# A change to a kernel

A Trainium2 kernel in raw Bass for eight cores. Each change is traced through the code before it is run; then its result is given, and at the end why.

## The inputs

From the reference program:

~~~python
D_MODEL = 1024
BATCH = 8
SEQ = 2048
DEPTH = 2
CHUNK = 64
N_MEM = 256
EPS = 1e-6
N_SUBLAYER_NORMS = 6
GDN_HEADS = 4
GDN_DK = 128
GDN_DV = 128
GDN_QK = GDN_HEADS * GDN_DK
GDN_VW = GDN_HEADS * GDN_DV
GDN_QKV = 2 * GDN_QK + GDN_VW
CONV_W = 4
MLA_HEADS = 4
MLA_Q_RANK = 256
MLA_KV_RANK = 256
MLA_NOPE = 128
MLA_ROPE = 64
MLA_V = 128
MLA_VW = MLA_HEADS * MLA_V
MLA_SCALE = (MLA_NOPE + MLA_ROPE) ** -0.5
ROPE_BASE = 10000.0
Q_BLOCK = 128
E_SECTIONS = (GDN_QKV, GDN_VW, GDN_HEADS, GDN_HEADS, MLA_Q_RANK, MLA_KV_RANK, MLA_ROPE)
E_IN = GDN_QKV + GDN_VW + 2 * GDN_HEADS + MLA_Q_RANK + MLA_KV_RANK + MLA_ROPE
E_MIX = GDN_VW + MLA_VW
LRU_WIDTH = D_MODEL
LRU_BLOCKS = 4
LRU_BW = LRU_WIDTH // LRU_BLOCKS
LRU_C = 8.0
XA_HEADS = 4
XA_HD = D_MODEL // XA_HEADS
D_FF = ((8 * D_MODEL + 3 * 256 - 1) // (3 * 256)) * 256
N_EVEN = (DEPTH + 1) // 2
N_ODD = DEPTH // 2
def setup_inputs(seed: int = 0) -> dict:
    key = jax.random.key(seed)
    ks = list(jax.random.split(key, 40))
    f32 = jnp.float32
    def nrm(shape, fan_in):
        return jax.random.normal(ks.pop(), shape, f32) * (fan_in ** -0.5)
    def gain(shape):
        return 1.0 + 0.05 * jax.random.normal(ks.pop(), shape, f32)
    def small(shape):
        return 0.01 * jax.random.normal(ks.pop(), shape, f32)
    x = jax.random.normal(ks.pop(), (BATCH, SEQ, D_MODEL), f32)
    mem = jax.random.normal(ks.pop(), (BATCH, N_MEM, D_MODEL), f32)
    offset = jax.random.randint(ks.pop(), (BATCH, 1), 0, 64, dtype=jnp.int32) * CHUNK
    positions = (offset + jnp.arange(SEQ, dtype=jnp.int32)[None, :]).astype(jnp.int32)
    e_a_log = jnp.log(jax.random.uniform(ks.pop(), (N_EVEN, GDN_HEADS), f32, 1.0, 16.0))
    dt = jnp.exp(jax.random.uniform(ks.pop(), (N_EVEN, GDN_HEADS), f32,
                                    math.log(1e-3), math.log(1e-1)))
    e_dt_bias = dt + jnp.log(-jnp.expm1(-dt))
    a0 = jax.random.uniform(ks.pop(), (N_ODD, LRU_WIDTH), f32, 0.9, 0.999)
    o_a_param = jnp.log(a0) - jnp.log1p(-a0)
    return {
        "x": x,
        "mem": mem,
        "positions": positions,
        "norm_gains": gain((DEPTH, N_SUBLAYER_NORMS, D_MODEL)),
        "mem_norm": gain((D_MODEL,)),
        "e_w_in": nrm((N_EVEN, D_MODEL, E_IN), D_MODEL),
        "e_conv_w": nrm((N_EVEN, CONV_W, GDN_QKV), CONV_W),
        "e_a_log": e_a_log,
        "e_dt_bias": e_dt_bias,
        "e_o_norm": gain((N_EVEN, GDN_DV)),
        "e_q_norm": gain((N_EVEN, MLA_Q_RANK)),
        "e_kv_norm": gain((N_EVEN, MLA_KV_RANK)),
        "e_w_uq": nrm((N_EVEN, MLA_Q_RANK, MLA_HEADS * (MLA_NOPE + MLA_ROPE)), MLA_Q_RANK),
        "e_w_ukv": nrm((N_EVEN, MLA_KV_RANK, MLA_HEADS * (MLA_NOPE + MLA_V)), MLA_KV_RANK),
        "e_w_out": nrm((N_EVEN, E_MIX, D_MODEL), E_MIX),
        "o_w_in": nrm((N_ODD, D_MODEL, 2 * LRU_WIDTH), D_MODEL),
        "o_conv_w": nrm((N_ODD, CONV_W, LRU_WIDTH), CONV_W),
        "o_conv_b": small((N_ODD, LRU_WIDTH)),
        "o_gate_a_w": nrm((N_ODD, LRU_BLOCKS, LRU_BW, LRU_BW), LRU_BW),
        "o_gate_a_b": small((N_ODD, LRU_WIDTH)),
        "o_gate_x_w": nrm((N_ODD, LRU_BLOCKS, LRU_BW, LRU_BW), LRU_BW),
        "o_gate_x_b": small((N_ODD, LRU_WIDTH)),
        "o_a_param": o_a_param,
        "o_w_out": nrm((N_ODD, LRU_WIDTH, D_MODEL), LRU_WIDTH),
        "xa_wq": nrm((DEPTH, D_MODEL, D_MODEL), D_MODEL),
        "xa_wkv": nrm((DEPTH, D_MODEL, 2 * D_MODEL), D_MODEL),
        "xa_wo": nrm((DEPTH, D_MODEL, D_MODEL), D_MODEL),
        "ffn_w_in": nrm((DEPTH, D_MODEL, 2 * D_FF), D_MODEL),
        "ffn_w_out": nrm((DEPTH, D_FF, D_MODEL), D_FF),
    }
~~~

## The kernel

This version passes the check below. Parts that the changes do not touch are left out, as marked.

~~~python
import numpy as np
import ml_dtypes
import concourse.bass as bass
import concourse.mybir as mybir
from concourse.bass_utils import run_bass_kernel_spmd
F32 = mybir.dt.float32
BF16 = mybir.dt.bfloat16
I32 = mybir.dt.int32
AF = mybir.ActivationFunctionType
ALU = mybir.AluOpType
AX = mybir.AxisListType
SIZE = {F32: 4, BF16: 2, I32: 4}
T = 2048
# ... lines 14 to 19 left out
SB_LO = 16512
SB_HI = 229344
PI = float(np.pi)
class Sig:
    def __init__(self, sem, known):
        self.sem = sem
# ... lines 26 to 28 left out
    def up(self, *event, by=1):
        self.n += by
        self.counts[event] = self.n
        return by
    def at(self, *event):
        return 1 if self.known is None else self.known[event]
class Sems:
# ... lines 36 to 38 left out
        self.all = {}
    def __call__(self, name):
        if name not in self.all:
            known = None if self.plan is None else self.plan[name]
            self.all[name] = Sig(self.nc.alloc_semaphore(name), known)
# ... lines 44 to 46 left out
class Map:
    def __init__(self, nc, lo=SB_LO, hi=SB_HI, tag=""):
        self.nc = nc
        self.top = lo
        self.hi = hi
        self.tag = tag
        self.n = 0
    def tile(self, name, shape, dtype, parts=128):
        size = SIZE[dtype]
        for s in shape:
            size *= s
        off = (self.top + 63) // 64 * 64
        assert off + size <= self.hi, "SBUF is full at " + name
        self.top = off + size
        self.n += 1
        t = self.nc.alloc_sbuf_tensor_at("%s_%s%d" % (name, self.tag, self.n), [parts] + list(shape), dtype, offset=off)
        return t[tuple(slice(None) for _ in range(len(shape) + 1))]
# ... lines 64 to 80 left out
def lay_out(nc, plan):
    k = K()
    k.nc = nc
    k.S = Sems(nc, plan)
# ... lines 85 to 92 left out
    k.ident = m.tile("ident", (128,), BF16)
# ... lines 94 to 103 left out
    k.ones_bf = m.tile("ones_bf", (128,), BF16)
    mix = m.top
    k.c_qnT = m.tile("c_qnT", (2, T), BF16)
    k.c_kvnT = m.tile("c_kvnT", (2, T), BF16)
    k.ka = m.tile("ka", (T,), BF16)
    k.cos = m.tile("cos", (T,), F32)
    k.sin = m.tile("sin", (T,), F32)
    k.rank_cols = m.tile("rank_cols", (2, 2), F32)
    core = m.top
    k.qkvT = m.tile("qkvT", (12, T), BF16)
    k.zs = m.tile("zs", (16, 512), BF16)
    k.abraw = m.tile("abraw", (16, 8), F32)
    k.ssq = m.tile("ssq", (16, 8), F32)
    k.invf = m.tile("invf", (1,), F32)
    k.wkr = m.tile("wkr", (8, 64), BF16)
    k.wab = m.tile("wab", (8, 8), BF16)
    k.prev3 = m.tile("prev3", (12, 3), F32)
    k.conv_cols = m.tile("conv_cols", (12, 4), F32)
    mx = Map(nc, SB_LO, SB_LO + 65536, "f")
    k.hT = mx.tile("hT", (8, T), BF16)
    k.xs = [mx.tile("xs", (D,), F32) for _ in range(8)]
    mm_ = Map(nc, k.mix_lo, k.mix_lo + 32768, "g")
    k.wsl = [mm_.tile("wsl", (8, 128), BF16) for _ in range(6)]
    k.xc = [mm_.tile("xc", (1024,), F32) for _ in range(3)]
    k.g_sq = [mm_.tile("gsq", (1024,), BF16) for _ in range(2)]
    k.a_hb = [mm_.tile("hb", (D,), BF16) for _ in range(2)]
    k.a_sq = [k.zs[:, 8 + j, :] for j in range(4)]
    k.rq, k.rkv = [k.zs[:, 12 + 2 * j:14 + 2 * j, :].rearrange("p a b -> p (a b)").bitcast(F32) for j in range(2)]
    k.wz = k.qkvT[:, 4:12, 1024:1536]
    k.wlat = k.qkvT[:, 4:12, 1536:2048]
    k.rt = [k.qkvT[:, j, 1024:2048].bitcast(F32) for j in range(4)]
    k.ang, k.tf = [k.qkvT[:, 4 * j:4 * j + 4, 0:1024].bitcast(F32) for j in range(2)]
    k.ti = k.qkvT[:, 8:12, 0:1024].bitcast(I32)
    k.posi = k.ti
    h4 = (4, 128)
    mx = Map(nc, SB_LO, SB_LO + 65536, "x")
    k.g_all, k.lnb, k.beta_all, k.gc_all, k.egc, k.egl, k.edec, k.bg, k.lrq, k.lrk, k.r1, k.col = [
        mx.tile(name, (16, 4), F32) for name in ("g_all", "lnb", "beta_all", "gc_all", "egc", "egl", "edec", "bg",
                                                 "lrq", "lrk", "r1", "col")]
    k.lr = mx.tile("lr", (16, 8), F32)
    k.alog = mx.tile("alog", (4,), F32)
# ... lines 145 to 162 left out
    k.aqkT, k.kdec, k.vb = [
        [mx.tile(name, h4, BF16) for _ in range(3)] for name in ("aqkT", "kdec", "vb")]
    k.U0, k.Lo, k.kbg, k.TT, k.wT, k.qgT = [
        [mx.tile(name, h4, BF16) for _ in range(2)] for name in ("U0", "Lo", "kbg", "TT", "wT", "qgT")]
# ... lines 167 to 178 left out
    mx = Map(nc, SB_LO, SB_LO + 65536, "q")
# ... lines 180 to 201 left out
    k.mx = [m.tile("mx", (4,), F32) for _ in range(2)]
# ... lines 203 to 216 left out
    k.f_hT = m.tile("hT", (8, 1024), BF16)
# ... lines 218 to 222 left out
    k.r_hT = [m.tile("hT", (8, 1024), BF16) for _ in range(2)]
# ... lines 224 to 238 left out
    k.u_a1, k.u_a2, k.u_a3 = [[m.tile(name, (1024,), F32) for _ in range(2)] for name in ("A1", "A2", "A3")]
# ... lines 240 to 243 left out
def bank(k, b, n=1):
    return k.ps[:, b * 512:(b + n) * 512]
def bank_bf(k, b):
    return k.ps[:, b * 512:(b + 1) * 512].bitcast(BF16)
def mm(pe, out, pairs):
    ins = None
    for i, (a, b) in enumerate(pairs):
        ins = pe.matmul(out, a, b, start=(i == 0), stop=(i == len(pairs) - 1))
    return ins
# ... lines 253 to 260 left out
    act, S = k.nc.scalar, k.S
# ... lines 262 to 270 left out
    act, S = k.nc.scalar, k.S
# ... lines 272 to 280 left out
    act, S = k.nc.scalar, k.S
# ... lines 282 to 285 left out
            S("act_hT").sem, S("act_hT").up(st, t))
def dve_norm(k, st, tiles, hb, gain):
    dve, S = k.nc.vector, k.S
# ... lines 289 to 307 left out
    pe, S = k.nc.tensor, k.S
    pe.wait_ge(S("consts").sem, S("consts").at("all"))
    for i, t in enumerate(tiles):
        pe.wait_ge(S("dve_h").sem, S("dve_h").at(st, t))
        if i >= len(banks):
            pe.wait_ge(S("act_hT").sem, S("act_hT").at(st, tiles[i - len(banks)]))
# ... lines 314 to 318 left out
def sp_gain(k, st, row):
    S = k.S
    k.nc.sync.dma_start(out=k.gain, in_=row.partition_broadcast(128)).then_inc(S("gain_in").sem, S("gain_in").up(st, by=16))
def dve_gain(k, st):
    S = k.S
# ... lines 324 to 327 left out
    act, S = k.nc.scalar, k.S
# ... lines 329 to 342 left out
    dve, S = k.nc.vector, k.S
# ... lines 344 to 348 left out
def pool_post(k, st, i, t, tmp):
    pool, S = k.nc.gpsimd, k.S
    pool.wait_ge(S("dve_post").sem, S("dve_post").at(st, t))
    pool.tensor_tensor(out=k.x[:, t, :], in0=k.x[:, t, :], in1=tmp[i % 2], op=ALU.add).then_inc(
        S("pool_x").sem, S("pool_x").up(st, t))
def pe_out(k, st, src, wout, base):
    pe, S = k.nc.tensor, k.S
    order = list(range(16))
    for i, t in enumerate(order):
# ... lines 358 to 361 left out
        py = bank(k, base + 2 * (i % 2), 2)
        for nb in range(2):
            ins = mm(pe, py[:, nb * 512:(nb + 1) * 512],
                     [(src[t // 8][:, kc, (t % 8) * 128:(t % 8 + 1) * 128], wout(kc, nb)) for kc in range(8)])
# ... lines 366 to 379 left out
def group_bank(c):
    return 2 * (c % 3)
# ... lines 382 to 395 stand in the diff
        sp.dma_start(out=k.xs[t % 8], in_=xv[:, t, :]).then_inc(s.sem, s.up(t, by=16))
    stage_end(k, sp, "sp", "front")
def pool_front(k):
    pool, S, d = k.nc.gpsimd, k.S, k.dram
    w_in = d["e_w_in"][0].rearrange("(kc kp) n -> kp kc n", kp=128)
    g = S("front_pool")
    for name, dst, c0, c1 in (("wlat", k.wlat, 2056, 2568), ("wkr", k.wkr, 2568, 2632), ("wz", k.wz, 1536, 2048),
                              ("wab", k.wab, 2048, 2056)):
        pool.dma_start(out=dst, in_=w_in[:, :, c0:c1]).then_inc(S(name + "_in").sem, S(name + "_in").up(by=16))
# ... lines 405 to 409 left out
    for hf in range(2):
        for tb in (2 * hf, 2 * hf + 1):
            tbs = slice(tb * 512, (tb + 1) * 512)
            pool.wait_ge(S("dve_krope").sem, S("dve_krope").at(tb, 3))
            pool.tensor_tensor(out=k.ka[0:32, tbs], in0=k.rt[0][0:32, :], in1=k.rt[1][0:32, :], op=ALU.subtract
                               ).then_inc(g.sem, g.up("krope", tb, 0))
            pool.tensor_tensor(out=k.ka[32:64, tbs], in0=k.rt[2][32:64, :], in1=k.rt[3][32:64, :], op=ALU.add
                               ).then_inc(g.sem, g.up("krope", tb))
            pool.wait_ge(g.sem, g.n)
        for c in range(12):
            n = hf * 12 + c + 4
            if n < 24:
                pool_group_load(k, n)
            if hf == 0 and c < 8:
                pool_front_rstd(k, 8 + c)
            if 1 <= c <= 8:
                pool_square(k, hf, c - 1)
    stage_end(k, pool, "pool", "front")
def pool_group_load(k, n):
    pool, S = k.nc.gpsimd, k.S
    c = n % 12
    if n >= 6:
        pool.wait_ge(S("front_pe").sem, S("front_pe").at("c", (n - 6) // 12, (n - 6) % 12))
    s = S("wsl%d_in" % (n % 6))
    pool.dma_start(out=k.wsl[n % 6], in_=k.dram["e_w_in"][0].rearrange("(kc kp) n -> kp kc n", kp=128)[
        :, :, c * 128:(c + 1) * 128]).then_inc(s.sem, s.up(n, by=16))
def pool_front_rstd(k, t):
    pool, S = k.nc.gpsimd, k.S
    g = S("front_pool")
    col = k.rs[:, t:t + 1]
    pool.wait_ge(S("act_sumsq").sem, S("act_sumsq").at("front", t))
    pool.tensor_scalar(out=col, in0=k.ss[:, t:t + 1], scalar1=float(D * EPS), scalar2=None, op0=ALU.add).then_inc(
# ... lines 442 to 444 left out
def pool_square(k, hf, c):
    pool, S = k.nc.gpsimd, k.S
    g, e = S("front_pool"), S("front_pe")
    src = k.qkvT[:, c, hf * 1024:(hf + 1) * 1024]
    pool.wait_ge(S("front_act").sem, S("front_act").at("silu", hf, c))
    if c >= 2:
        pool.wait_ge(e.sem, e.at("ss", hf, c - 2))
    elif hf:
        pool.wait_ge(e.sem, e.at("ss", 0, 6 + c))
    pool.tensor_tensor(out=k.g_sq[c % 2], in0=src, in1=src, op=ALU.mult).then_inc(g.sem, g.up("sq", hf, c))
# ... lines 455 to 482 stand in the diff
            tt = hf * 8 + t
            ins = mm(pe, pb[:, t * 8:(t + 1) * 8],
                     [(k.hT[:, kc, tt * 128:(tt + 1) * 128], k.wab[:, kc, :]) for kc in range(8)])
        ins.then_inc(e.sem, e.up("ab", hf))
        for c in range(12):
            n = hf * 12 + c
            pe.wait_ge(S("wsl%d_in" % (n % 6)).sem, S("wsl%d_in" % (n % 6)).at(n))
# ... lines 490 to 496 stand in the diff
                         [(k.wsl[n % 6][:, kc, :], k.hT[:, kc, hf * 1024 + tb * 512:hf * 1024 + (tb + 1) * 512])
                          for kc in range(8)])
            ins.then_inc(e.sem, e.up("c", hf, c))
            if hf == 0 and c < 8:
# ... lines 501 to 507 stand in the diff
    pe.wait_ge(S("dve_h").sem, S("dve_h").at("front", t))
    if t >= 9:
        pe.wait_ge(S("act_hT").sem, S("act_hT").at("front", t - 1))
    elif t == 8:
        pe.wait_ge(S("dve_krope").sem, S("dve_krope").at(1, 3))
    elif t >= 2:
        pe.wait_ge(S("act_hT").sem, S("act_hT").at("front", t - 2))
    for c in range(8):
        ins = pe.transpose(bank_bf(k, b)[:, c * 128:(c + 1) * 128], k.a_hb[t % 2][:, c * 128:(c + 1) * 128], k.ident)
    ins.then_inc(S("pe_hT").sem, S("pe_hT").up("front", t))
def pe_latents(k, tb):
    pe, S = k.nc.tensor, k.S
    v = S("front_dve")
    tbs = slice(tb * 512, (tb + 1) * 512)
# ... lines 522 to 542 stand in the diff
    pe.wait_ge(g.sem, g.at("sq", hf, c))
    for t in range(8):
        o = 64 + t * 8 + c
        ins = pe.matmul(bank(k, 7)[:, o:o + 1], k.g_sq[c % 2][:, t * 128:(t + 1) * 128], k.ones_bf[:, 0:1],
                        start=True, stop=True)
    ins.then_inc(e.sem, e.up("ss", hf, c))
def act_front(k):
    act, S = k.nc.scalar, k.S
    e, a = S("front_pe"), S("front_act")
    act_front_sum(k, 0)
    for t in range(8):
# ... lines 554 to 578 stand in the diff
    act.wait_ge(S("xs%d_in" % (t % 8)).sem, S("xs%d_in" % (t % 8)).at(t))
    if sq.n:
        act.wait_ge(sq.sem, sq.n)
    act.activation(out=k.junk, in_=k.xs[t % 8], func=AF.Square, accum_out=k.ss[:, t:t + 1]).then_inc(
        sq.sem, sq.up("front", t))
def act_front_hT(k, t):
    act, S = k.nc.scalar, k.S
    act.wait_ge(S("pe_hT").sem, S("pe_hT").at("front", t))
# ... lines 587 to 605 stand in the diff
        act.activation(out=dst, in_=dst, func=AF.Exp, scale=-0.5).then_inc(r.sem, r.up(tb, j))
def act_tap(k, hf, c):
    act, S = k.nc.scalar, k.S
    a = S("front_act")
    act.wait_ge(S("front_pe").sem, S("front_pe").at("c", hf, c))
    if (hf, c) >= (0, 3):
        before = (hf, c - 3) if c >= 3 else (0, 9 + c)
        act.wait_ge(a.sem, a.at("silu", *before))
    act.activation(out=k.xc[c % 3], in_=bank(k, group_bank(c), 2), func=AF.Copy, scale=k.conv_cols[:, c, 3:4]
                   ).then_inc(a.sem, a.up("tap", hf, c))
def act_silu(k, hf, c):
    act, S = k.nc.scalar, k.S
    v, a = S("front_dve"), S("front_act")
# ... lines 619 to 621 left out
    act.activation(out=k.qkvT[:, c, hf * 1024:(hf + 1) * 1024], in_=k.xc[c % 3], func=AF.Silu).then_inc(
        a.sem, a.up("silu", hf, c))
def dve_front(k):
    dve, S = k.nc.vector, k.S
# ... lines 626 to 634 stand in the diff
        for c in range(12):
            if hf == 0 and c < 8:
                dve_front_h(k, 8 + c)
            dve_taps(k, hf, c)
        tiles = slice(hf * 8, hf * 8 + 8)
# ... lines 640 to 644 left out
    stage_end(k, dve, "dve", "front")
def dve_front_h(k, t):
    dve, S = k.nc.vector, k.S
    h = S("dve_h")
    dve.wait_ge(S("front_pool").sem, S("front_pool").at("rstd", t))
    if t >= 2:
# ... lines 651 to 665 stand in the diff
        dve.tensor_scalar(out=k.tf, in0=k.ang, scalar1=shift, scalar2=1.0 / (2 * PI), op0=ALU.add,
                          op1=ALU.mult).then_inc(g.sem, g.up(name, 0))
        dve.wait_ge(g.sem, g.n)
        dve.tensor_copy(out=k.ti, in_=k.tf).then_inc(g.sem, g.up(name, 1))
        dve.wait_ge(g.sem, g.n)
        dve.tensor_copy(out=k.tf, in_=k.ti).then_inc(g.sem, g.up(name, 2))
        dve.wait_ge(g.sem, g.n)
        dve.scalar_tensor_tensor(out=k.tf, in0=k.tf, scalar=-2 * PI, in1=k.ang, op0=ALU.mult,
                                 op1=ALU.add).then_inc(g.sem, g.up(name, 3))
        dve.wait_ge(g.sem, g.n)
        dve.tensor_scalar(out=k.tf, in0=k.tf, scalar1=shift, scalar2=3.1415925, op0=ALU.add,
                          op1=ALU.min).then_inc(g.sem, g.up(name, 4))
        dve.wait_ge(g.sem, g.n)
        dve.tensor_scalar(out=k.tf, in0=k.tf, scalar1=-3.1415925, scalar2=None, op0=ALU.max).then_inc(
            g.sem, g.up(name))
# ... lines 681 to 686 stand in the diff
    else:
        dve.wait_ge(S("front_pool").sem, S("front_pool").at("krope", tb - 1))
    dve.wait_ge(S("pe_krope").sem, S("pe_krope").at(tb))
    x1, x2 = bank(k, 6)[0:32, :], bank(k, 6)[32:64, :]
    dve.tensor_tensor(out=k.rt[0][0:32, :], in0=x1, in1=k.cos[0:32, tbs], op=ALU.mult).then_inc(kq.sem, kq.up(tb, 0))
    dve.tensor_tensor(out=k.rt[1][0:32, :], in0=x2, in1=k.sin[32:64, tbs], op=ALU.mult).then_inc(kq.sem, kq.up(tb, 1))
# ... lines 693 to 706 stand in the diff
    X = bank(k, group_bank(c), 2)
    xc = k.xc[c % 3]
    w = k.conv_cols
    dve.wait_ge(S("front_act").sem, S("front_act").at("tap", hf, c))
    for sh in (1, 2, 3):
        if sh > 1:
            dve.wait_ge(v.sem, v.n)
        dve.scalar_tensor_tensor(out=xc[:, sh:], in0=X[:, 0:1024 - sh], scalar=w[:, c, 3 - sh:4 - sh],
                                 in1=xc[:, sh:], op0=ALU.mult, op1=ALU.add).then_inc(v.sem, v.up("tap", sh, hf, c))
    if hf == 0:
        dve.tensor_copy(out=k.prev3[:, c, :], in_=X[:, 1021:1024]).then_inc(v.sem, v.up("conv", hf, c))
    else:
        for j in range(3):
            dve.wait_ge(v.sem, v.n)
            dve.scalar_tensor_tensor(out=xc[:, 0:3 - j], in0=k.prev3[:, c, j:3], scalar=w[:, c, j:j + 1],
                                     in1=xc[:, 0:3 - j], op0=ALU.mult, op1=ALU.add).then_inc(
# ... lines 723 to 732 left out
    ins = None
    for h in range(4):
        ins = pe.matmul(out[:, h, :], lhs[:, h, :], rhs[:, h, :], start=True, stop=True)
    return ins
def turns(pe, out, src, ident):
    ins = None
    for h in range(4):
        ins = pe.transpose(out[:, h, :], src[:, h, :], ident)
# ... lines 741 to 745 left out
def pe_gdn(k):
    pe, S = k.nc.tensor, k.S
    stage_begin(k, pe, "gdn")
    e = S("gdn_pe")
    pe.wait_ge(S("gdn_consts2").sem, S("gdn_consts2").at("all"))
# ... lines 751 to 754 left out
    mm(pe, bank(k, 6)[:, 64:128], [(k.ones_f, flat(k.g_all))]).then_inc(e.sem, e.up("sums"))
# ... lines 756 to 793 left out
    pe, S = k.nc.tensor, k.S
# ... lines 795 to 806 left out
    pe, S = k.nc.tensor, k.S
# ... lines 808 to 810 left out
    pe, S = k.nc.tensor, k.S
# ... lines 812 to 834 left out
    pe, S = k.nc.tensor, k.S
# ... lines 836 to 843 left out
    pe, S = k.nc.tensor, k.S
# ... lines 845 to 849 left out
    pe, S = k.nc.tensor, k.S
# ... lines 851 to 853 left out
    pe, S = k.nc.tensor, k.S
# ... lines 855 to 857 left out
        pe.wait_ge(a.sem, a.at(i - 1, "S"))
# ... lines 859 to 863 left out
        ins = mm(pe, b4(k, 6)[:, h, :], [(k.TT[i % 2][:, h, :], k.vb[i % 3][:, h, :]),
                                         (k.wT[i % 2][:, h, :], k.S_b[:, h, :])])
    ins.then_inc(e.sem, e.up(i, "new"))
def pe_read(k, i):
    pe, S = k.nc.tensor, k.S
# ... lines 869 to 875 left out
        ins = mm(pe, b4(k, 7)[:, h, :], [(k.qgT[i % 2][:, h, :], k.S_b[:, h, :]),
                                         (k.aqkT[i % 3][:, h, :], k.vnew[:, h, :])])
    ins.then_inc(e.sem, e.up(i, "O"))
def pe_outT(k, i):
    pe, S = k.nc.tensor, k.S
# ... lines 881 to 883 left out
    act, S = k.nc.scalar, k.S
# ... lines 885 to 909 left out
    act, S = k.nc.scalar, k.S
# ... lines 911 to 929 left out
        act.wait_ge(v.sem, v.at(r, "S"))
        act.copy(out=k.S_b, in_=k.S_f).then_inc(a.sem, a.up(r, "S"))
# ... lines 932 to 963 left out
    act, S = k.nc.scalar, k.S
# ... lines 965 to 973 left out
        ins = k.nc.scalar.activation(out=out[:, h, :], in_=dt[:, h, :], func=AF.Exp, bias=k.col[:, i, h:h + 1])
    return ins
def act_P(k, i, j):
    act, S = k.nc.scalar, k.S
# ... lines 978 to 980 left out
    act, S = k.nc.scalar, k.S
# ... lines 982 to 988 left out
    dve, S = k.nc.vector, k.S
# ... lines 990 to 1032 left out
def dve_gdn_round(k, p):
    dve, S = k.nc.vector, k.S
# ... lines 1035 to 1071 left out
        dve.wait_ge(a.sem, a.at(r - 1, "S") if r else a.at("egl"))
# ... lines 1073 to 1075 left out
        ins.then_inc(v.sem, v.up(r, "S"))
# ... lines 1077 to 1086 left out
    if there(r):
        zs = k.zs[:, r, :].rearrange("p (h d) -> p h d", d=128)
# ... lines 1089 to 1099 left out
    dve, S = k.nc.vector, k.S
# ... lines 1101 to 1110 left out
    pool, S, d = k.nc.gpsimd, k.S, k.dram
# ... lines 1112 to 1119 left out
    pool, S = k.nc.gpsimd, k.S
# ... lines 1121 to 1158 left out
    sp, S = k.nc.sync, k.S
# ... lines 1160 to 1162 left out
    for t, src in ((k.alog, d["e_a_log"][0]), (k.dtb, d["e_dt_bias"][0])):
        sp.dma_start(out=t, in_=src.partition_broadcast(128)).then_inc(
            S("gdn_consts").sem, S("gdn_consts").up("gates", by=16))
    for name, t in (("triu_f32", k.triu), ("ones_f32", k.ones_f), ("maskA_f32", k.maskA), ("maskS_f32", k.maskS),
                    ("ident_f32", k.ident_f), ("same01_bf", k.same01), ("off01_bf", k.off01)):
        sp.dma_start(out=t, in_=d[name]).then_inc(S("gdn_consts2").sem, S("gdn_consts2").up(name, by=16))
    sp.dma_start(out=k.on_col, in_=d["e_o_norm"][0].rearrange("(p o) -> p o", o=1)).then_inc(
        S("gdn_consts2").sem, S("gdn_consts2").up("all", by=16))
    sp.wait_ge(S("gdn_dve").sem, S("gdn_dve").at("gbT"))
    for w in range(2):
        sp.dma_start(out=k.gates[w], in_=k.gbT[:, w, :]).then_inc(S("gates_out").sem, S("gates_out").up(w, by=16))
# ... lines 1174 to 1183 left out
AUG = 82
# ... lines 1185 to 1222 left out
    sp, S, d = k.nc.sync, k.S, k.dram
    stage_begin(k, sp, "mla")
    for h in range(4):
        sp.dma_start(out=k.qa[h][64:AUG, :], in_=d["qmask_bf"]).then_inc(S("qmask_in").sem, S("qmask_in").up(h, by=16))
# ... lines 1227 to 1235 left out
        sp.dma_start(out=k.x[:, q * 4:(q + 1) * 4, :], in_=xv[:, q * 4:(q + 1) * 4, :]).then_inc(
            S("x_in").sem, S("x_in").up(q, by=16))
    stage_end(k, sp, "sp", "mla")
def pool_mla(k):
    pool, S, d = k.nc.gpsimd, k.S, k.dram
# ... lines 1241 to 1246 left out
    for tb in range(4):
        tbs = slice(tb * 512, (tb + 1) * 512)
# ... lines 1249 to 1255 left out
    what, h, tb = PROJ[n]
    return (k.S("dve_v") if what == "v" else k.S("act_qk")), PROJ[n]
def pe_mla(k):
    pe, S = k.nc.tensor, k.S
    stage_begin(k, pe, "mla")
    pe.wait_ge(S("wu_in").sem, S("wu_in").at("ukv"))
    for tb in range(4):
        tbs = slice(tb * 512, (tb + 1) * 512)
# ... lines 1264 to 1269 left out
    for n, (what, h, tb) in enumerate(PROJ):
        tbs = slice(tb * 512, (tb + 1) * 512)
# ... lines 1272 to 1310 left out
    pe, S = k.nc.tensor, k.S
# ... lines 1312 to 1318 left out
        ins = mm(pe, out[:, c - c0:ce - c0], [(k.qn[h][:, blk], k.kn[h][:, c:ce]),
                                              (k.qa[h][0:AUG, blk], k.ka[0:AUG, c:ce])])
    ins.then_inc(S("pe_top").sem, S("pe_top").up(u, what))
def pe_row(k, u):
    pe, S = k.nc.tensor, k.S
# ... lines 1324 to 1326 left out
        ins = pe.matmul(bank(k, top_bank(u, -1))[0:66, j * 128:(j + 1) * 128], k.mz[:, j, :], k.ident, start=True,
                        stop=True)
# ... lines 1329 to 1334 left out
    pe, S = k.nc.tensor, k.S
# ... lines 1336 to 1347 left out
    pe, S = k.nc.tensor, k.S
# ... lines 1349 to 1359 left out
def act_mla(k):
    act, S = k.nc.scalar, k.S
    stage_begin(k, act, "mla")
    for what, h, tb in PROJ:
# ... lines 1364 to 1366 left out
        dst = k.qn[h] if what == "q" else k.kn[h]
# ... lines 1368 to 1375 left out
    act, S = k.nc.scalar, k.S
# ... lines 1377 to 1384 left out
    act, S = k.nc.scalar, k.S
# ... lines 1386 to 1392 left out
def dve_mla(k):
    dve, S = k.nc.vector, k.S
# ... lines 1395 to 1397 left out
    for tb in range(4):
        tbs = slice(tb * 512, (tb + 1) * 512)
# ... lines 1400 to 1405 left out
    for n, (what, h, tb) in enumerate(PROJ):
# ... lines 1407 to 1423 left out
    dve, S = k.nc.vector, k.S
# ... lines 1425 to 1431 left out
    dve, S = k.nc.vector, k.S
# ... lines 1433 to 1452 left out
    dve, S = k.nc.vector, k.S
# ... lines 1454 to 1459 left out
    pool, S, d = k.nc.gpsimd, k.S, k.dram
    kv = d["xa_wkv"][l].rearrange("(kc kp) n -> kp kc n", kp=128)
    for name, t, src in (("xwk", k.xwk, kv[:, :, 0:D]),
                         ("xwqT", k.xwqT, d["xa_wqT"][l].rearrange("(c p) n -> p c n", p=128)),
                         ("xwv", k.xwv, kv[:, :, D:2 * D]),
                         ("xwo", k.xwo, d["xa_wo"][l].rearrange("(c p) n -> p c n", p=128))):
# ... lines 1466 to 1468 left out
    pool, S, d = k.nc.gpsimd, k.S, k.dram
# ... lines 1470 to 1494 left out
    sp, S, d = k.nc.sync, k.S, k.dram
    st = "xa%d" % l
    stage_begin(k, sp, st)
    sp.dma_start(out=k.memt, in_=d["mem"].rearrange("(t p) d -> p t d", p=128)).then_inc(
        S("mem_in").sem, S("mem_in").up(l, by=16))
    sp.dma_start(out=k.gmem, in_=d["mem_norm"].partition_broadcast(128)).then_inc(
        S("gmem_in").sem, S("gmem_in").up(l, by=16))
    sp_gain(k, ("xa", l), d["norm_gains"][l, 2, :])
    sp.dma_start(out=k.gain2, in_=d["norm_gains"][l, 3, :].partition_broadcast(128)).then_inc(
        S("gain2_in").sem, S("gain2_in").up(l, by=16))
    sp.wait_ge(S("pe_y").sem, S("pe_y").at(st, 0))
    sp.dma_start(out=k.gain3, in_=d["norm_gains"][l, 4, :].partition_broadcast(128)).then_inc(
        S("gain3_in").sem, S("gain3_in").up(l, by=16))
# ... lines 1508 to 1925 left out
def dve_ffn_h(k, l, t):
# ... lines 1927 to 1931 left out
    dve.scalar_tensor_tensor(out=k.f_hb[t % 2], in0=k.x[:, t, :], scalar=k.rs[:, t:t + 1], in1=k.gain3, op0=ALU.mult,
                             op1=ALU.mult).then_inc(S("dve_h").sem, S("dve_h").up(("ffn", l), t))
# ... lines 1934 to 1963 left out
def pool_lru(k):
# ... lines 1965 to 1974 left out
    for u in range(8):
# ... lines 1976 to 1980 left out
        for t in LATE[u]:
            pool_lru_rstd(k, t)
# ... lines 1983 to 1992 stand in the diff
            for q in range(2):
                pool.dma_start(out=k.o_wout[:, 4 * q:4 * q + 4, :], in_=w_o[:, 4 * q:4 * q + 4, :]).then_inc(
                    S("wout_in").sem, S("wout_in").up("out1" if q else ("out1", 0), by=16))
# ... lines 1996 to 2001 left out
def pool_lru_wx(k, u):
# ... lines 2003 to 2006 left out
    pool.dma_start(out=k.wx[u % 2], in_=k.dram["o_w_in"][0].rearrange("(kc kp) n -> kp kc n", kp=128)[
        :, :, n * 256:(n + 1) * 256]).then_inc(w.sem, w.up(u, by=16))
def pool_lru_wy(k, u):
# ... lines 2010 to 2013 left out
    pool.dma_start(out=k.ga[u % 2], in_=d["o_gate_a_w"][0, n].rearrange("(dc dp) e -> dp dc e", dp=128)).then_inc(
        w.sem, w.up(u, "a", by=16))
    pool.dma_start(out=k.gx[u % 2], in_=d["o_gate_x_w"][0, n].rearrange("(dc dp) e -> dp dc e", dp=128)).then_inc(
        w.sem, w.up(u, "x", by=16))
    pool.dma_start(out=k.wy[u % 2], in_=d["o_w_in"][0].rearrange("(kc kp) n -> kp kc n", kp=128)[
        :, :, D + n * 256:D + (n + 1) * 256]).then_inc(w.sem, w.up(u, by=16))
def pool_lru_rstd(k, t):
# ... lines 2021 to 2024 left out
    pool.tensor_scalar(out=col, in0=k.ss[:, t:t + 1], scalar1=float(D * EPS), scalar2=None, op0=ALU.add).then_inc(
# ... lines 2026 to 2035 left out
def sp_lru(k):
# ... lines 2037 to 2039 left out
    sp.dma_start(out=k.lru_cols, in_=d["lru_cols"]).then_inc(S("lru_cols_in").sem, S("lru_cols_in").up(by=16))
    sp.wait_ge(S("dve_h").sem, S("dve_h").at("lru", 15))
# ... lines 2042 to 2108 left out
def act_lru(k):
# ... lines 2110 to 2124 left out
    for u in range(8):
        n, hf = UNITS[u]
        for c in range(2):
# ... lines 2128 to 2130 left out
            for j, (name, what, dst) in enumerate((("r", "Ga", k.u_a1[c]), ("i", "Gx", k.u_a2[c]))):
                act.wait_ge(e.sem, e.at(what, u, c))
                act.activation(out=dst, in_=pair(k, j), func=AF.Tanh, scale=0.5, bias=k.hbias[:, ch, j:j + 1]).then_inc(
# ... lines 2134 to 2138 left out
        for c in range(2):
            ch = 2 * n + c
            act.wait_ge(a.sem, a.at("r", u, c))
            act.activation(out=k.u_a3[c], in_=k.u_a1[c], func=AF.Exp, scale=k.c1[:, ch:ch + 1],
                           bias=k.c1[:, ch:ch + 1]).then_inc(a.sem, a.up("a", u, c))
        for c in range(2):
            act.wait_ge(a.sem, a.at("a", u, c))
            act.activation(out=k.u_a1[c], in_=k.u_a3[c], func=AF.Square).then_inc(a.sem, a.up("a2", u, c))
        for c in range(2):
            act.wait_ge(e.sem, e.at("Y", u, c))
            if u:
                act.wait_ge(g.sem, g.at("m", u - 1, c))
# ... lines 2151 to 2157 stand in the diff
    stage_end(k, act, "act", "lru")
def act_lru_sum(k, t):
# ... lines 2160 to 2165 left out
def act_lru_hT(k, t, b):
    act, S = k.nc.scalar, k.S
    act.wait_ge(S("pe_hT").sem, S("pe_hT").at("lru", t))
    act.copy(out=k.r_hT[t // 8][:, :, (t % 8) * 128:(t % 8 + 1) * 128],
             in_=bank_bf(k, b).rearrange("p (c t) -> p c t", t=128)).then_inc(S("act_hT").sem, S("act_hT").up("lru", t))
# ... lines 2171 to 2179 left out
def dve_lru(k):
# ... lines 2181 to 2193 left out
    for u in range(8):
# ... lines 2195 to 2199 left out
            dve_lru_h(k, t)
        for c in range(2):
# ... lines 2202 to 2207 stand in the diff
            dve.wait_ge(v.sem, v.at("ix", u, c))
            dve.tensor_tensor(out=k.u_a2[c], in0=k.u_a2[c], in1=k.u_a1[c], op=ALU.mult).then_inc(
# ... lines 2210 to 2214 left out
            dve.tensor_tensor_scan(out=hs, data0=k.u_a3[c], data1=k.u_a2[c],
                                   initial=0.0 if hf == 0 else k.carry[:, ch:ch + 1], op0=ALU.mult,
                                   op1=ALU.add).then_inc(v.sem, v.up("scan", u, c))
# ... lines 2218 to 2221 left out
def dve_lru_h(k, t):
# ... lines 2223 to 2226 left out
    dve.scalar_tensor_tensor(out=k.r_hb[t % 3], in0=k.x[:, t, :], scalar=k.rs[:, t:t + 1], in1=k.gain, op0=ALU.mult,
                             op1=ALU.mult).then_inc(S("dve_h").sem, S("dve_h").up("lru", t))
def dve_lru_conv(k, u, c):
# ... lines 2230 to 2237 left out
    for sh in (1, 2, 3):
        if sh > 1:
            dve.wait_ge(v.sem, v.n)
        dve.scalar_tensor_tensor(out=xc[:, sh:], in0=X[:, 0:1024 - sh], scalar=w[:, ch, 3 - sh:4 - sh],
                                 in1=xc[:, sh:], op0=ALU.mult, op1=ALU.add).then_inc(v.sem, v.up(("tap", sh), u, c))
    if hf == 0:
        dve.tensor_copy(out=k.rprev[:, ch, :], in_=X[:, 1021:1024]).then_inc(v.sem, v.up("conv", u, c))
    else:
        for j in range(3):
            dve.wait_ge(v.sem, v.n)
            dve.scalar_tensor_tensor(out=xc[:, 0:3 - j], in0=k.rprev[:, ch, j:3], scalar=w[:, ch, j:j + 1],
                                     in1=xc[:, 0:3 - j], op0=ALU.mult, op1=ALU.add).then_inc(
# ... lines 2250 to 2350 left out
def consts():
# ... lines 2352 to 2360 left out
    return {
# ... lines 2362 to 2366 left out
        "inv_freq": np.tile((np.float32(10000.0) ** (-np.arange(0, 64, 2, dtype=np.float32) / np.float32(64))
# ... lines 2368 to 2408 left out
~~~

## The check

Each version is built for the chip and then run in the instruction-level simulator with its race detector on. The run must end, and the outputs must be finite and agree with the reference within bounds. A version can fail by a data race, a semaphore race, a deadlock, NaN or inf, wrong values, a read of memory that it has not written, or a refusal by the build. The simulator fills memory that was never written with NaN and refuses most reads of bytes that still belong to an earlier tile.

## Change 1, to the kernel above

~~~diff
--- before.py
+++ after.py
@@ -382,14 +382,19 @@
 def sp_front(k):
     sp, S, d = k.nc.sync, k.S, k.dram
     xv = d["x"].rearrange("(t p) d -> p t d", p=128)
-    sp_gain(k, "mla", d["norm_gains"][0, 0, :])
     for t in range(16):
-        if t == 4:
-            for name, dst in (("ident_bf", k.ident), ("ones_bf", k.ones_bf), ("rank_cols", k.rank_cols),
-                              ("conv_cols", k.conv_cols), ("inv_freq", k.invf), ("kmask_bf", k.ka[64:AUG, :])):
-                sp.dma_start(out=dst, in_=d[name]).then_inc(S("consts").sem, S("consts").up(name, by=16))
+        if t == 1:
+            sp_gain(k, "mla", d["norm_gains"][0, 0, :])
+            sp.dma_start(out=k.ident, in_=d["ident_bf"]).then_inc(S("ident_in").sem, S("ident_in").up(by=16))
+        if t == 3:
             sp.dma_start(out=k.posi, in_=d["positions"].partition_broadcast(128)).then_inc(
-                S("consts").sem, S("consts").up("all", by=16))
+                S("pos_in").sem, S("pos_in").up("pos", by=16))
+            sp.dma_start(out=k.invf, in_=d["inv_freq"]).then_inc(S("pos_in").sem, S("pos_in").up("all", by=16))
+        if t == 6:
+            for name, dst in (("ones_bf", k.ones_bf), ("rank_cols", k.rank_cols), ("conv_cols", k.conv_cols),
+                              ("kmask_bf", k.ka[64:AUG, :])):
+                sp.dma_start(out=dst, in_=d[name]).then_inc(
+                    S("consts").sem, S("consts").up("all" if name == "kmask_bf" else name, by=16))
         if t >= 8:
             sp.wait_ge(S("dve_h").sem, S("dve_h").at("front", t - 8))
         s = S("xs%d_in" % (t % 8))
@@ -455,28 +460,28 @@
 def pe_front(k):
     pe, S = k.nc.tensor, k.S
     e, a, v, g = S("front_pe"), S("front_act"), S("front_dve"), S("front_pool")
-    pe.wait_ge(S("consts").sem, S("consts").at("all"))
-    for t in range(8):
+    pe.wait_ge(S("ident_in").sem, 16)
+    for t in range(4):
         pe_front_hT(k, t)
     for hf in range(2):
-        if hf == 0:
-            pe.wait_ge(S("wlat_in").sem, 16)
-            pe.wait_ge(S("wkr_in").sem, 16)
         for tb in (2 * hf, 2 * hf + 1):
+            if tb == 0:
+                pe.wait_ge(S("wlat_in").sem, 16)
             pe_latents(k, tb)
-        if hf == 0:
-            pe.wait_ge(S("wz_in").sem, 16)
-            pe.wait_ge(S("wab_in").sem, 16)
-        for t in range(hf * 8, hf * 8 + 8):
-            if t % 8 < 2:
-                pe.wait_ge(S("dve_lat").sem, S("dve_lat").at(2 * hf + 1))
-            else:
-                pe.wait_ge(a.sem, a.at("z", t - 2))
-            mm(pe, bank(k, 4 + t % 2), [(k.hT[:, kc, t * 128:(t + 1) * 128], k.wz[:, kc, :]) for kc in range(8)]
-               ).then_inc(e.sem, e.up("z", t))
+            if tb == 0:
+                for t in range(4, 8):
+                    pe_front_hT(k, t)
+                pe.wait_ge(S("wkr_in").sem, 16)
+                pe.wait_ge(S("consts").sem, S("consts").at("all"))
+            pe_latents_sums(k, tb)
+            if tb == 0:
+                pe.wait_ge(S("wz_in").sem, 16)
+                for t in range(4):
+                    pe_z(k, t)
         pb = bank(k, 7)
         if hf == 0:
-            pe.wait_ge(S("act_hT").sem, S("act_hT").at("front", 7))
+            pe.wait_ge(S("wab_in").sem, 16)
+            pe.wait_ge(a.sem, a.at("z", 3))
         else:
             pe.wait_ge(v.sem, v.at("gates", 0))
         for t in range(8):
@@ -490,7 +495,9 @@
             if c >= 3:
                 pe.wait_ge(v.sem, v.at("conv", hf, c - 3))
             elif c == 2:
-                pe.wait_ge(a.sem, a.at("z", hf * 8 + 7))
+                pe.wait_ge(S("dve_lat").sem, S("dve_lat").at(2 * hf + 1, 1))
+            else:
+                pe.wait_ge(S("dve_lat").sem, S("dve_lat").at(2 * hf + 1, c))
             X = bank(k, group_bank(c), 2)
             for tb in range(2):
                 ins = mm(pe, X[:, tb * 512:(tb + 1) * 512],
@@ -501,7 +508,27 @@
                 pe_front_hT(k, 8 + c)
             if 3 <= c <= 10:
                 pe_sums(k, hf, c - 3)
+            t = z_tile(hf, c)
+            if t is not None:
+                pe_z(k, t)
     stage_end(k, pe, "pe", "front")
+def z_tile(hf, c):
+    if hf == 0:
+        return c - 4 if c >= 8 else None
+    return 8 + c if c < 8 else None
+def pe_z(k, t):
+    pe, S = k.nc.tensor, k.S
+    e, a = S("front_pe"), S("front_act")
+    if t == 0:
+        pe.wait_ge(S("act_hT").sem, S("act_hT").at("front", 7))
+    elif t == 4:
+        pe.wait_ge(S("act_hT").sem, S("act_hT").at("front", 15))
+    elif t == 8:
+        pe.wait_ge(S("dve_krope").sem, S("dve_krope").at(3, 3))
+    else:
+        pe.wait_ge(a.sem, a.at("z", t - 1))
+    mm(pe, bank(k, 7 if t < 4 else 6), [(k.hT[:, kc, t * 128:(t + 1) * 128], k.wz[:, kc, :]) for kc in range(8)]
+       ).then_inc(e.sem, e.up("z", t))
 def pe_front_hT(k, t):
     pe, S = k.nc.tensor, k.S
     b = 6 + t % 2 if t < 8 else 6
@@ -522,21 +549,28 @@
     pe.wait_ge(S("act_hT").sem, S("act_hT").at("front", 15 if tb >= 2 else 4 * tb + 3))
     if tb == 2:
         pe.wait_ge(v.sem, v.at("conv", 0, 11))
-    elif tb:
-        pe.wait_ge(S("dve_lat").sem, S("dve_lat").at(tb - 1))
     for cc in range(4):
+        if tb in (1, 3) and cc % 2 == 0:
+            pe.wait_ge(S("dve_lat").sem, S("dve_lat").at(tb - 1, cc // 2))
         mm(pe, bank(k, cc), [(k.wlat[:, kc, cc * 128:(cc + 1) * 128], k.hT[:, kc, tbs]) for kc in range(8)]
            ).then_inc(S("pe_lat").sem, S("pe_lat").up(tb, cc))
+def pe_latents_sums(k, tb):
+    pe, S = k.nc.tensor, k.S
+    tbs = slice(tb * 512, (tb + 1) * 512)
+    for j in range(2):
+        pe.wait_ge(S("act_latsq").sem, S("act_latsq").at(tb, 2 * j + 1))
+        if tb in (1, 3):
+            pe.wait_ge(S("act_latr").sem, S("act_latr").at(tb - 1, j))
+        mm(pe, bank(k, 4 + j), [(k.ones_bf, k.a_sq[2 * j]), (k.ones_bf, k.a_sq[2 * j + 1])]).then_inc(
+            S("pe_latss").sem, S("pe_latss").up(tb, j))
     if tb == 0:
         pe.wait_ge(S("act_hT").sem, S("act_hT").at("front", 6))
-    elif tb != 2:
+    elif tb == 2:
+        pe.wait_ge(S("front_act").sem, S("front_act").at("z", 7))
+    else:
         pe.wait_ge(S("dve_krope").sem, S("dve_krope").at(tb - 1, 3))
     mm(pe, bank(k, 6)[0:64, :], [(k.wkr[:, kc, :], k.hT[:, kc, tbs]) for kc in range(8)]).then_inc(
         S("pe_krope").sem, S("pe_krope").up(tb))
-    pe.wait_ge(S("act_latsq").sem, S("act_latsq").at(tb, 3))
-    for j in range(2):
-        mm(pe, bank(k, 4 + j), [(k.ones_bf, k.a_sq[2 * j]), (k.ones_bf, k.a_sq[2 * j + 1])]).then_inc(
-            S("pe_latss").sem, S("pe_latss").up(tb, j))
 def pe_sums(k, hf, c):
     pe, S = k.nc.tensor, k.S
     e, g = S("front_pe"), S("front_pool")
@@ -554,25 +588,37 @@
         if t + 1 < 8:
             act_front_sum(k, t + 1)
         act_front_hT(k, t)
+        if t == 3:
+            act_latents_sq(k, 0)
+    act_latents(k, 0)
     for name, dst in (("sin", k.sin), ("cos", k.cos)):
         act.wait_ge(S("dve_trig").sem, S("dve_trig").at(name))
         act.activation(out=dst.rearrange("p (a b) -> p a b", b=512), in_=k.tf, func=AF.Sin).then_inc(S("act_trig").sem, S("act_trig").up(name))
+    for t in range(4):
+        act_z(k, t)
     for hf in range(2):
         for tb in (2 * hf, 2 * hf + 1):
-            act_latents(k, tb)
-        for t in range(hf * 8, hf * 8 + 8):
-            act.wait_ge(e.sem, e.at("z", t))
-            act.activation(out=k.zs[:, t, :], in_=bank(k, 4 + t % 2), func=AF.Silu).then_inc(a.sem, a.up("z", t))
+            if tb:
+                act_latents_sq(k, tb)
+                act_latents(k, tb)
         for c in range(13):
             if hf == 0 and c < 8:
                 act_front_sum(k, 8 + c)
             if c < 12:
                 act_tap(k, hf, c)
+            if hf == 0 and c < 8:
+                act_front_hT(k, 8 + c)
             if c >= 1:
                 act_silu(k, hf, c - 1)
-            if hf == 0 and c < 8:
-                act_front_hT(k, 8 + c)
+            t = z_tile(hf, c)
+            if t is not None:
+                act_z(k, t)
     stage_end(k, act, "act", "front")
+def act_z(k, t):
+    act, S = k.nc.scalar, k.S
+    e, a = S("front_pe"), S("front_act")
+    act.wait_ge(e.sem, e.at("z", t))
+    act.activation(out=k.zs[:, t, :], in_=bank(k, 7 if t < 4 else 6), func=AF.Silu).then_inc(a.sem, a.up("z", t))
 def act_front_sum(k, t):
     act, S = k.nc.scalar, k.S
     sq = S("act_sumsq")
@@ -587,19 +633,21 @@
     act.copy(out=k.hT[:, :, t * 128:(t + 1) * 128],
              in_=bank_bf(k, 6 + t % 2 if t < 8 else 6).rearrange("p (c t) -> p c t", t=128)).then_inc(
         S("act_hT").sem, S("act_hT").up("front", t))
-def act_latents(k, tb):
-    act, S = k.nc.scalar, k.S
-    r = S("act_latr")
+def act_latents_sq(k, tb):
+    act, S = k.nc.scalar, k.S
     for cc in range(4):
         act.wait_ge(S("pe_lat").sem, S("pe_lat").at(tb, cc))
         if tb:
             act.wait_ge(S("pe_latss").sem, S("pe_latss").at(tb - 1, 1))
         act.activation(out=k.a_sq[cc], in_=bank(k, cc), func=AF.Square).then_inc(
             S("act_latsq").sem, S("act_latsq").up(tb, cc))
+def act_latents(k, tb):
+    act, S = k.nc.scalar, k.S
+    r = S("act_latr")
     for j, dst in ((0, k.rq), (1, k.rkv)):
         act.wait_ge(S("pe_latss").sem, S("pe_latss").at(tb, j))
         if tb:
-            act.wait_ge(S("dve_lat").sem, S("dve_lat").at(tb - 1))
+            act.wait_ge(S("dve_lat").sem, S("dve_lat").at(tb - 1, j))
         act.activation(out=dst, in_=bank(k, 4 + j), func=AF.Ln, scale=1.0 / 256, bias=EPS).then_inc(
             r.sem, r.up(tb, j, "ln"))
         act.wait_ge(r.sem, r.n)
@@ -626,9 +674,12 @@
     e, a, v = S("front_pe"), S("front_act"), S("front_dve")
     dve_gain(k, "mla")
     dve.wait_ge(S("dve_gain").sem, S("dve_gain").at("mla"))
-    for t in range(8):
+    for t in range(4):
         dve_front_h(k, t)
-    dve_tables(k)
+    dve_tables(k, 0)
+    for t in range(4, 8):
+        dve_front_h(k, t)
+    dve_tables(k, 1)
     for hf in range(2):
         for tb in (2 * hf, 2 * hf + 1):
             dve_latents(k, tb)
@@ -651,15 +702,16 @@
         dve.wait_ge(S("pe_hT").sem, S("pe_hT").at("front", t - 2))
     dve.scalar_tensor_tensor(out=k.a_hb[t % 2], in0=k.xs[t % 8], scalar=k.rs[:, t:t + 1], in1=k.gain, op0=ALU.mult,
                              op1=ALU.mult).then_inc(h.sem, h.up("front", t))
-def dve_tables(k):
+def dve_tables(k, which):
     dve, S = k.nc.vector, k.S
     g = S("dve_trig")
-    dve.wait_ge(S("consts").sem, S("consts").at("all"))
-    dve.tensor_copy(out=k.ang, in_=k.posi).then_inc(g.sem, g.up("pos"))
-    dve.wait_ge(g.sem, g.n)
-    dve.tensor_scalar(out=k.ang, in0=k.ang, scalar1=k.invf[:, 0:1], scalar2=None, op0=ALU.mult).then_inc(
-        g.sem, g.up("ang"))
-    for name, shift in (("sin", 0.0), ("cos", PI / 2)):
+    if which == 0:
+        dve.wait_ge(S("pos_in").sem, S("pos_in").at("all"))
+        dve.tensor_copy(out=k.ang, in_=k.posi).then_inc(g.sem, g.up("pos"))
+        dve.wait_ge(g.sem, g.n)
+        dve.tensor_scalar(out=k.ang, in0=k.ang, scalar1=k.invf[:, 0:1], scalar2=None, op0=ALU.mult).then_inc(
+            g.sem, g.up("ang"))
+    for name, shift in ((("sin", 0.0), ("cos", PI / 2))[which],):
         dve.wait_ge(g.sem, g.n)
         if name == "cos":
             dve.wait_ge(S("act_trig").sem, S("act_trig").at("sin"))
@@ -681,6 +733,13 @@
 def dve_latents(k, tb):
     dve, S = k.nc.vector, k.S
     tbs = slice(tb * 512, (tb + 1) * 512)
+    dve.wait_ge(S("consts").sem, S("consts").at("all"))
+    for j, src, dst, r in ((0, 0, k.c_qnT, k.rq), (1, 2, k.c_kvnT, k.rkv)):
+        dve.wait_ge(S("act_latr").sem, S("act_latr").at(tb, j))
+        for cc in range(2):
+            ins = dve.scalar_tensor_tensor(out=dst[:, cc, tbs], in0=bank(k, src + cc),
+                                           scalar=k.rank_cols[:, cc, j:j + 1], in1=r, op0=ALU.mult, op1=ALU.mult)
+        ins.then_inc(S("dve_lat").sem, S("dve_lat").up(tb, j))
     kq = S("dve_krope")
     if tb == 0:
         dve.wait_ge(S("act_trig").sem, S("act_trig").at("cos"))
@@ -693,14 +752,6 @@
     dve.tensor_tensor(out=k.rt[2][32:64, :], in0=x1, in1=k.sin[0:32, tbs], op=ALU.mult).then_inc(kq.sem, kq.up(tb, 2))
     dve.tensor_tensor(out=k.rt[3][32:64, :], in0=x2, in1=k.cos[32:64, tbs], op=ALU.mult).then_inc(
         kq.sem, kq.up(tb, 3))
-    for cc in range(2):
-        dve.wait_ge(S("act_latr").sem, S("act_latr").at(tb, 0))
-        dve.scalar_tensor_tensor(out=k.c_qnT[:, cc, tbs], in0=bank(k, cc), scalar=k.rank_cols[:, cc, 0:1],
-                                 in1=k.rq, op0=ALU.mult, op1=ALU.mult)
-        dve.wait_ge(S("act_latr").sem, S("act_latr").at(tb, 1))
-        ins = dve.scalar_tensor_tensor(out=k.c_kvnT[:, cc, tbs], in0=bank(k, 2 + cc),
-                                       scalar=k.rank_cols[:, cc, 1:2], in1=k.rkv, op0=ALU.mult, op1=ALU.mult)
-    ins.then_inc(S("dve_lat").sem, S("dve_lat").up(tb))
 def dve_taps(k, hf, c):
     dve, S = k.nc.vector, k.S
     v = S("front_dve")
@@ -1983,10 +2034,6 @@
         if u + 1 < 8:
             for c in range(2):
                 pool_xcb(k, u + 1, c)
-        for c in range(2):
-            pool.wait_ge(a.sem, a.at("a2", u, c))
-            pool.tensor_scalar(out=k.u_a1[c], in0=k.u_a1[c], scalar1=-1.0, scalar2=-1e-30, op0=ALU.add,
-                               op1=ALU.min).then_inc(g.sem, g.up("1-a2", u, c))
         if u == 7:
             pool.wait_ge(e.sem, e.at("Y", 7, 1))
             w_o = k.dram["o_w_out"][0].rearrange("(kc kp) n -> kp kc n", kp=128)
@@ -2151,7 +2198,7 @@
             act.activation(out=k.u_g1[c], in_=pair(k, c), func=AF.Gelu_apprx_tanh).then_inc(
                 a.sem, a.up("gelu", u, c))
         for c in range(2):
-            act.wait_ge(g.sem, g.at("1-a2", u, c))
+            act.wait_ge(v.sem, v.at("1-a2", u, c))
             act.activation(out=k.u_a1[c], in_=k.u_a1[c], func=AF.Sqrt, scale=-0.25).then_inc(a.sem, a.up("sqrt", u, c))
         for t in LATE[u]:
             act_lru_hT(k, t, lru_hT_bank(u, t))
@@ -2202,6 +2249,10 @@
             dve.wait_ge(a.sem, a.at("i", u, c))
             dve.scalar_tensor_tensor(out=k.u_a2[c], in0=k.u_a2[c], scalar=1.0, in1=k.u_xc[u % 3][c], op0=ALU.add,
                                      op1=ALU.mult).then_inc(v.sem, v.up("ix", u, c))
+        for c in range(2):
+            dve.wait_ge(a.sem, a.at("a2", u, c))
+            dve.tensor_scalar(out=k.u_a1[c], in0=k.u_a1[c], scalar1=-1.0, scalar2=-1e-30, op0=ALU.add,
+                              op1=ALU.min).then_inc(v.sem, v.up("1-a2", u, c))
         for c in range(2):
             ch = 2 * n + c
             dve.wait_ge(a.sem, a.at("sqrt", u, c))
~~~

### Trace

1. Hunks in order.
 - `sp_front`: constants split over `ident_in`, `pos_in` and `consts`, issued at t = 1, 3 and 6.
 - `pe_front`: four transposes, then latents(0), four more transposes, sums, z tiles 0 to 3. The z tiles leave banks 4/5 for banks 7/6 and move into the group loop.
 - `z_tile`, `pe_z`: new; they touch `front_pe` "z", `front_act` "z", `k.wz`, `k.hT`.
 - `pe_latents`, `pe_latents_sums`: split, with `dve_lat` counted per j.
 - `act_front`, `act_z`, `act_latents_sq`, `act_latents`: reordered to match.
 - `dve_front`, `dve_tables(which)`, `dve_latents`: tables split in two, norms ahead of the rope products.
 - LRU: `1-a2` moves from Pool to DVE, semaphore `v`.

2. Constants. `pos_in` takes 16 for "pos" and 32 for "all", and DVE waits for 32, so both DMAs have landed whichever is first. `consts` ends at "all" = 64 with four DMAs. The Trainium skill says only the full count shows that DMAs sharing a semaphore have landed, and 64 is full. `rank_cols` is read behind `dve.wait_ge(S("consts")...at("all"))`. `conv_cols` is read by `act_tap` behind `front_pe` "c", which PE issues after its own `consts` wait. `ones_bf` is first used in the sums, after that wait. `ident` has `pe.wait_ge(S("ident_in").sem, 16)`. All covered.

3. Could the prologue deadlock? PE does transposes 0 to 3, then latents(0), which waits `act_hT` 3. ACT runs `act_latents_sq(k, 0)` after copy 3, while PE goes on to transposes 4 to 7. DVE does h 0 to 3, table sin, h 4 to 7, then waits `act_trig` "sin". ACT reaches sin after `act_latents(k, 0)`, which needs `pe_latss`(0, j); PE issues that after transpose 7 and the `wlat`, `wkr` and `consts` waits. No link turns back on itself. z(0) waits `act_hT` 7 and z(1) waits `a` z(0); ACT does z 0 to 3 after the two trig activations, and cos needs only DVE's second table. No cycle.

4. Banks in the first half. `b` for z(0..3) is bank 7, whose last transposed tile 7 was copied under `act_hT` 7. `ab` writes bank 7 after `a.at("z", 3)`. Group c = 0 uses banks 0/1 after `dve_lat`(1, 0), c = 1 uses banks 2/3 after (1, 1), and c = 2 uses banks 4/5 after (1, 1), by which time ACT has read 4/5 for `rq` and `rkv`. Transpose 8 on bank 6 waits `dve_krope`(1, 3). z(4) waits `act_hT` 15, and z(5..7) each wait the preceding z. krope(2) waits z 7. Banks are ordered.

5. Where do the z results land? `k.zs[:, t, :]` shares storage with `a_sq` (zs 8 to 11) and `rq`, `rkv` (zs 12 to 15). Only t = 0 to 7 are written in the first half. z(8) comes after PE's sums(3), which read `a_sq`. z(12) comes after group c = 1, which waited `dve_lat`(3, 1), so DVE has finished with `rkv`. These aliases close.

6. What holds the z weights? `k.wz = k.qkvT[:, 4:12, 1024:1536]`. They share bytes with the q/k/v output: `act_silu` writes `k.qkvT[:, c, hf * 1024:(hf + 1) * 1024]`. With hf = 0 it writes columns 0 to 1023, clear of `wz`. With hf = 1 and c = 4 it writes row 4, columns 1024 to 2047, which contains `wz[:, 0, :]` entire. Before the change all z tiles 8 to 15 stood ahead of the group loop of hf = 1, and ACT finished their silus before any `act_silu(1, c)`. Now `z_tile(1, c)` returns 8 + c for c < 8, so z(13), z(14) and z(15) are issued after groups 5, 6 and 7. Does anything hold the overwrite back?

7. Trace ACT at hf = 1. Iteration c = 4: tap(1,4), silu(1,3) on row 3, z(12). Iteration c = 5: tap(1,5), silu(1,4) on row 4, z(13). Iteration c = 6: tap(1,6), silu(1,5) on row 5, z(14). PE: group 4, sums(1), z(12); group 5, sums(2), z(13); group 6, sums(3), z(14).
 z(12) is safe, since ACT waits `front_pe` z(12) before reaching silu(1,4).
 For z(13), PE waits only `a.at("z", 12)`, and earlier in that trip the load of its `wsl` weights, conv(1,2) and sq(1,2). None of those comes after silu(1,4). In the other direction, silu(1,4) follows tap(1,5), which waits group "c"(1,5), issued before z(13), and follows DVE's work on channel group 4. Neither waits for z(13). The waits of silu in lines 619 to 621 are left out but unchanged; since ACT's own z silus used to precede it, the old text needed no z wait there.

8. So z(13) on PE reads `wz[:, 0, :]` while ACT's silu(1,4) writes the same bytes, with no semaphore either way. The engines run independently and synchronise only through semaphores, as the Trainium skill's architecture page states. This is a data race in SBUF. For z(14) an order does exist, and the wrong one: PE waits `a.at("z", 13)`, which ACT increments after silu(1,4) in its queue, so z(14) multiplies by silu outputs instead of weights. z(15) has rows 4 and 5 destroyed. Finite but wrong gates follow.

9. `wlat` (columns 1536 to 2047 of the same rows) is last read by latents(3), before the hf = 1 loop, so it is safe. `rt` rows 0 to 3 are read by Pool; `krope` is ordered by lines unprinted for silu, and its place ahead of the loop is unchanged.

10. LRU: DVE waits `a2`, writes `u_a1` in place, and ACT's sqrt waits `v` "1-a2". SBUF operands are legal on DVE. ACT's `a2` waits on nothing later, so no cycle arises. This closes.

11. Weighing: the z weights of tiles 13 to 15 are overwritten. The unordered pair z(13) against silu(1,4) is met during the run and exists on every schedule for a detector that judges by ordering; the wrong values of z(14) and z(15) would show only in the later comparison. The forecast is a data race, with wrong values as its sequel.

Verdict before the run: it fails with a data race (chance of passing: 4 in 100).

### Result

The version deadlocked.

~~~text
DeadlockException: Deadlock detected!
simulate(): machine quiescent with 5 timeline(s) still parked — deadlock:
  Core 0: ACT waits for PE, PE waits for ACT.
  Core 0: ACT is stuck at I-14206 (EventSemaphore, just before kernel.py:621): front_pe (Sem100) is 29 and must be >= 32. PE I-1126 (Matmult, kernel.py:251) would add 1, but comes 131 instructions after I-995, where PE is stuck; 28 more instructions would add to it.
  Core 0: PE is stuck at I-995 (EventSemaphore, just before kernel.py:251): act_latsq (Sem112) is 8 and must be >= 10. ACT I-14210 (Activation, kernel.py:642) would add 1, but comes 4 instructions after I-14206, where ACT is stuck; 7 more instructions would add to it.
  Core 0: PL is stuck at I-21541 (EventSemaphore, just before kernel.py:419): dve_krope (Sem118) is 8 and must be >= 12. DVE I-18233 (TensorTensor, kernel.py:750) would add 1, but comes 8 instructions after I-18225, where DVE is stuck; 7 more instructions would add to it.
  Core 0: SP is stuck at I-22739 (EventSemaphore, just before kernel.py:1215): stage_end (Sem126) is 1 and must be >= 5. PL I-21589 (Drain, just after kernel.py:459) would add 1, but comes 48 instructions after I-21541, where PL is stuck; 48 more instructions would add to it.
  Core 0: DVE is stuck at I-18225 (EventSemaphore, just before kernel.py:740): act_latr (Sem117) is 8 and must be >= 10. ACT I-14222 (Activation, kernel.py:651) would add 1, but comes 16 instructions after I-14206, where ACT is stuck; 7 more instructions would add to it.
~~~

## Trying a fix

ACT is parked at front_pe 29, needing 32. PE's first half adds z 0-3, "ab", twelve groups, eight "ss" and z 4-7: 29. The next three are "ab"(1), "c"(1,0) and z(8), so 32 is z(8). ACT's loop is `range(13)`, and `c - 4 if c >= 8` yields tile 8 at c = 12, which PE's `range(12)` never reaches. PE meanwhile needs act_latsq 10, the second square of block 2, which ACT issues after that z. A repair must bound the first half at c = 11. The weights in `wz` need a second mend: z(13) to z(15) trail or race silu(1,4), as steps 7 and 8 found. Two tiles per group for c = 0 to 3 end all z reads before that silu, keeping the interleave.

~~~diff
--- before.py
+++ after.py
@@ -509,12 +509,11 @@
             if 3 <= c <= 10:
                 pe_sums(k, hf, c - 3)
-            t = z_tile(hf, c)
-            if t is not None:
+            for t in z_tiles(hf, c):
                 pe_z(k, t)
     stage_end(k, pe, "pe", "front")
-def z_tile(hf, c):
+def z_tiles(hf, c):
     if hf == 0:
-        return c - 4 if c >= 8 else None
-    return 8 + c if c < 8 else None
+        return range(c - 4, c - 3) if 8 <= c < 12 else range(0)
+    return range(8 + 2 * c, 10 + 2 * c) if c < 4 else range(0)
 def pe_z(k, t):
     pe, S = k.nc.tensor, k.S
@@ -611,6 +610,5 @@
             if c >= 1:
                 act_silu(k, hf, c - 1)
-            t = z_tile(hf, c)
-            if t is not None:
+            for t in z_tiles(hf, c):
                 act_z(k, t)
     stage_end(k, act, "act", "front")
~~~

ACT leaves c = 12 without a z, so block 2's squares follow and PE moves on. In the second half z(15) precedes silu(1,4) in ACT's queue, behind a wait on PE's read. z(12) falls at c = 2, after dve_lat(3,1), so `rq` and `rkv` are free; bank 6 stays serial through the z waits. Left-out waits around the second half's silu and the moved "1-a2" could still hide a fault, since the run stopped before them. A pass is likely. Chance of passing: 80 in 100.

The patched version passed the check.

The patched version passed, which bears out the bound at c = 11 as the cure for the cycle, since the pairing leaves the count of trips alone; it was not run on a chip. The pairing was not run alone, so the overwrite that it prevents rests on the code. What it gives up is the spread: z(8) to z(15) sit in four groups instead of eight. For the deadlock alone, ACT's z call could instead have gone under `if c < 12:`.

## Why change 1 failed

The deciding rule comes from the code and the message: two queues deadlock when each waits for an increment queued behind the other's wait. Before the change both engines took the z tiles from `for t in range(hf * 8, hf * 8 + 8):`, ahead of the group loop, so ACT's extra trip reached no z. A chip would hang too (not run): the Trainium skill, "Debugging Trainium Hangs", names unsatisfiable semaphore waits as a cause of hangs.

The trace in hindsight. Step 5 went wrong: "Only t = 0 to 7 are written in the first half." It took PE's 12 trips for both engines and never ran ACT's last trip, where `z_tile(0, 12)` is 8. Step 3 tested only the prologue for cycles, and step 7 ran ACT's queue only at hf = 1. The printed `for c in range(13):`, next to `if c < 12:` guarding the tap alone, showed it.

Steps 6 to 8 hold as reading: `wz[:, 0, :]` lies in what silu(1, 4) writes, z(13) is not ordered against that write, and z(14) and z(15) come after it. Step 11 said that this pair "is met during the run", which is false: the cycle holds ACT at the end of hf = 0 and PE ahead of its group loop of hf = 1, so the pair was never reached. The patched version does not have it: z(14) and z(15) follow group 3, and ACT waits for z(15) before it issues silu(1, 4).

To carry over. When one index helper is called from loops on two engines, evaluate it at every engine's last trip, and compare the tile lists each queue issues, in order, before the next mutual wait.
